# A change to a kernel

A Trainium2 kernel in raw Bass. Each change is traced through the code before it is run; then its result is given, and at the end why.

## The inputs

From the reference program:

~~~python
D_MODEL = 1024
BATCH = 1
SEQ = 1024
DEPTH = 2
GRID_W = 64
N_META = 16
EPS = 1e-6
ATTN_HEADS = 8
ATTN_KV_HEADS = 2
HEAD_DIM = 128
KV_REP = ATTN_HEADS // ATTN_KV_HEADS
ROPE_AXIS_DIM = HEAD_DIM // 2
ROPE_THETA = 10000.0
Q_BLOCK = 128
ATTN_WIDTH = ATTN_HEADS * HEAD_DIM
KV_WIDTH = ATTN_KV_HEADS * HEAD_DIM
S5_WIDTH = D_MODEL
S5_GROUP = 16
S5_GROUPS = S5_WIDTH // S5_GROUP
S5_STATE = 64
EVEN_IN_WIDTH = 2 * ATTN_WIDTH + 2 * KV_WIDTH + 2 * S5_WIDTH
EVEN_SPLITS = (ATTN_WIDTH, ATTN_WIDTH + KV_WIDTH, ATTN_WIDTH + 2 * KV_WIDTH,
               2 * ATTN_WIDTH + 2 * KV_WIDTH, 2 * ATTN_WIDTH + 2 * KV_WIDTH + S5_WIDTH)
MLSTM_WIDTH = 2 * D_MODEL
MLSTM_HEADS = 8
MLSTM_HEAD_V = MLSTM_WIDTH // MLSTM_HEADS
MLSTM_HEAD_QK = MLSTM_HEAD_V // 2
CONV_W = 5
CHUNK = 64
PAD_FRONT = CHUNK - N_META
NEG_BIG = -1e9
N_EVEN = (DEPTH + 1) // 2
N_ODD = DEPTH // 2
kernel_name = 'hybrid_attn_s5_mlstm_encoder'
~~~

The reference program's inputs, by name, type and shape:

~~~text
x: float32 [1, 1024, 1024]
meta_tokens: float32 [16, 1024]
norm_pre: float32 [2, 1024]
norm_post: float32 [2, 1024]
w_in_even: float32 [1, 1024, 4608]
q_norm: float32 [1, 128]
k_norm: float32 [1, 128]
ssm_a_re: float32 [1, 2, 64, 64]
ssm_a_im: float32 [1, 2, 64, 64]
ssm_log_dt: float32 [1, 2, 64]
ssm_b_re: float32 [1, 2, 64, 64, 16]
ssm_b_im: float32 [1, 2, 64, 64, 16]
ssm_c_re: float32 [1, 2, 64, 16, 64]
ssm_c_im: float32 [1, 2, 64, 16, 64]
ssm_d: float32 [1, 1024]
w_glu: float32 [1, 1024, 1024]
b_glu: float32 [1, 1024]
w_out_even: float32 [1, 2048, 1024]
w_in_odd: float32 [1, 1024, 4096]
conv_w: float32 [1, 5, 2048]
conv_b: float32 [1, 2048]
w_q: float32 [1, 8, 256, 128]
w_k: float32 [1, 8, 256, 128]
w_v: float32 [1, 8, 256, 256]
w_igate: float32 [1, 2, 2048, 8]
b_igate: float32 [1, 2, 8]
w_fgate: float32 [1, 2, 2048, 8]
b_fgate: float32 [1, 2, 8]
w_ogate: float32 [1, 2048, 2048]
b_ogate: float32 [1, 2048]
head_norm: float32 [1, 2048]
mlstm_skip: float32 [1, 2048]
w_out_odd: float32 [1, 2048, 1024]
~~~

## The kernel

This version passes the check below. Parts that the changes do not touch are left out, as marked.

~~~python
from contextlib import ExitStack, contextmanager
import math
import numpy as np
import concourse.bass as bass
from concourse import mybir
D = 1024
L = 1040
META = 16
P = 128
KC = D // P
HEADS, KV, HD = 8, 2, 128
G, GP, NS = 64, 16, 64
T = P // GP
CH = L // T
GB = 8
W2 = 2048
MH, MV, MK = 8, 256, 128
# ... lines 18 to 27 left out
PIECES = [(0, 264), (264, 512), (776, 264)]
# ... lines 29 to 41 left out
class Signal:
    def __init__(self, sem, per=1, credit=0):
        self.sem, self.per, self.credit = sem, per, credit
    def start(self, eng):
        eng.sem_inc(self.sem, self.credit)
    def wait(self, eng, i, k):
        eng.wait_ge(self.sem, i * self.per + (k + self.credit))
class Steps:
    def __init__(self, eng, sem):
        self.eng, self.sem, self.n, self.base = eng, sem, 0, 0
    def __call__(self, instruction):
        instruction.then_inc(self.sem, 1)
        self.n += 1
        self.eng.wait_ge(self.sem, self.base + self.n)
# ... lines 56 to 61 left out
    def loop(self, count, per):
        before = self.n
        with self.eng.Fori(0, count) as i:
            self.n, self.base = 0, i * per + before
            yield i
            assert self.n == per, (self.n, per)
        self.n, self.base = before + count * per, 0
def trunk(nc, a, out):
    outer = ExitStack()
    Stage.finished = []
    with outer:
# ... lines 73 to 76 left out
        d = dict(
# ... lines 78 to 82 left out
            tab=dram("tab", G // GB, P, 2, 2, GB // 2 * T * GP),
# ... lines 84 to 90 left out
        given = dict(w=room[:, 0:2 * D].rearrange("p (b n) -> p b n", b=2),
                     x=[room[:, 2 * D + q * 2 * FIRST_COLS:2 * D + (q + 1) * 2 * FIRST_COLS].rearrange(
                         "p (k m) -> p k m", k=2) for q in range(4)],
                     w_loaded=[low.sem(f"w_loaded{b}") for b in range(2)],
                     x_loaded=[low.sem(f"x_loaded{b}") for b in range(4)],
                     raw=room[:, 0:2 * KC * P].rearrange("p (b k n) -> p b k n", b=2, k=KC))
# ... lines 97 to 101 left out
        with ExitStack() as even:
# ... lines 103 to 106 left out
            gates_stored = [se.sem(f"gates_stored{b}") for b in range(2)]
# ... lines 108 to 120 left out
                t["Z"] = Stage(nc, with_z).sb("Z", [P, CH + 1, 2, G])
# ... lines 122 to 126 left out
            given["ready"] = [[], [(glu_stored[b].sem, glu_stored[b].credit + 16 * (KC // 2)) for b in range(2)]]
        with ExitStack() as with_h:
            sh = Stage(nc, with_h)
            h = [sh.sb(n, [P, KC, L], F32R) for n in ("h_hi", "h_lo")]
            units, count = odd_units()
# ... lines 132 to 146 left out
            given["ready"] = [[(hh_stored[b], 16 * count) for b in range(2)] for count in (KC // 2, KC)]
# ... lines 148 to 150 left out
class Stage:
    count = 0
# ... lines 153 to 155 left out
    def sb(self, name, shape, dtype=F32):
        Stage.count += 1
        return self.stack.enter_context(self.nc.sbuf_tensor(f"{name}_{Stage.count}", shape, dtype))
    def ps(self, name, columns):
        Stage.count += 1
        return self.stack.enter_context(self.nc.psum_tensor(f"{name}_{Stage.count}", [P, columns], F32))
    def sem(self, name):
        Stage.count += 1
        self.sems.append(self.nc.alloc_semaphore(f"{name}_{Stage.count}"))
        return self.sems[-1]
    def flag(self, name, per=1, credit=0):
        return Signal(self.sem(name), per, credit)
# ... lines 168 to 181 left out
def constants(nc, top, a, c):
    NA = sum(n for _, n in COLS_A)
    c["ident"] = top.sb("ident", [P, P])
# ... lines 185 to 188 left out
    with stage(nc) as s:
        ra, rb = s.sb("ra", [P, P]), s.sb("rb", [P, P])
        pt = s.ps("pt", 512)
        loaded, turned = s.sem("params_loaded"), s.sem("turned")
        with nc.Block() as block:
            @block.sync
            def _(sp):
                sp.dma_start(c["ident"][:, :], a["ident"]).then_inc(loaded, 16)
                at = 0
                for name, n in COLS_A:
                    c[name] = at
                    sp.dma_start(ra[at:at + n, :], a[name].rearrange("(r p) -> r p", p=P)).then_inc(loaded, 16)
                    at += n
                sp.dma_start(rb[0:CONV * 16, :], a["conv_w"].rearrange("w (r p) -> (w r) p", p=P)).then_inc(loaded, 16)
            @block.vector
            def _(dve):
                nc.vector.memset(c["ones"][:, :], 1.0)
                nc.vector.memset(c["eps"][:, :], EPS)
                dve.wait_ge(turned, 1)
# ... lines 208 to 212 left out
            def _(pe):
                pe.wait_ge(loaded, 16 * (len(COLS_A) + 2))
                nc.tensor.transpose(pt[:, 0:NA], ra[0:NA, :], c["ident"][0:NA, 0:NA])
                nc.tensor.transpose(pt[:, 128:128 + CONV * 16], rb[0:CONV * 16, :],
                                    c["ident"][0:CONV * 16, 0:CONV * 16]).then_inc(turned, 1)
    a_cols = c["cols_a"]
    c["col"] = lambda name, i: a_cols[:, c[name] + i:c[name] + i + 1]
class Weights:
    def __init__(self, nc, s, units, raw, loaded, tiles=None):
# ... lines 222 to 224 left out
        self.raw, self.loaded = raw, loaded
        self.hi, self.lo = s.sb("w_hi", [P, 2, KC, P], F32R), s.sb("w_lo", [P, 2, KC, P], F32R)
        self.split = s.flag("w_split", per=2 * units, credit=4)
        self.used = s.flag("w_used", per=units, credit=2)
        self.steps = s.sem("split_steps")
    def load(self, sp, i, u, source):
        self.split.wait(sp, i, 2 * (u - 1))
        half = self.tiles[u] // 2
        for part in range(2):
            tiles = slice(part * half, (part + 1) * half)
            sp.dma_start(self.raw[:, u % 2, tiles, :], source[:, tiles, :]).then_inc(self.loaded[u % 2][part], 16)
    def split_all(self, gp, turns, ones):
        self.split.start(gp)
        do = Steps(gp, self.steps)
        with do.loop(turns, 2 * self.units) as i:
            for u in range(self.units):
                b, half = u % 2, self.tiles[u] // 2
                for part in range(2):
                    gp.wait_ge(self.loaded[b][part], i * (8 * self.units) + 16 * (u // 2 + 1))
                    if part == 0:
                        self.used.wait(gp, i, u - 1)
                    tiles = slice(part * half, (part + 1) * half)
                    hi, lo, raw = self.hi[:, b, tiles], self.lo[:, b, tiles], self.raw[:, b, tiles]
                    one = ones[:, 0:1].unsqueeze(2).broadcast_to([P, half, P])
                    do(self.nc.gpsimd.tensor_tensor(hi, raw, one, ALU.mult))
                    self.nc.gpsimd.tensor_tensor(lo, raw, hi.bitcast(F32), ALU.subtract).then_inc(self.split.sem, 1)
    def product(self, pe, i, u, region, x, first=True, last=True, between=None):
        b, kc = u % 2, self.tiles[u]
        for k in range(kc):
            if k % (kc // 2) == 0:
                self.split.wait(pe, i, 2 * u + 1 + k // (kc // 2))
            hi, lo = x(k)
            for w, z in ((self.hi, lo), (self.hi, hi), (self.lo, hi)):
                for off, n in PIECES:
                    ins = self.nc.tensor.matmul(region[:, PO + off:PO + off + n], w[:, b, k, :], z[:, off:off + n],
                                                start=(first and k == 0 and w is self.hi and z is lo),
                                                stop=(last and k == kc - 1 and w is self.lo))
            if between is not None and k < kc - 1:
                between(k)
        ins.then_inc(self.used.sem, 1)
        return ins
def pair(x):
    return lambda k: (x[0][:, k, :], x[1][:, k, :])
ROWS = []
# ... lines 269 to 275 stand in the diff
        sp.dma_start(dst[0:META - off, :], a["meta_tokens"][off:META, :]).then_inc(sem, 16)
        sp.dma_start(dst[META - off:m, :], a["x"][0:off + m - META, :]).then_inc(sem, 16)
        return 32
    sp.dma_start(dst[0:m, :], a["x"][off - META:off - META + m, :]).then_inc(sem, 16)
    return 16
def project_rows(nc, a, d, c, w_out, cat, layer, tiles, given, stored, out=None, h=None, then=None, then_sums=None):
    HK, SL, HQ = KC, 3, 2
    NQ = HK // HQ
    NTL = len(tiles)
    groups = [tiles[g:g + SL] for g in range(0, NTL, SL)]
    NG = len(groups)
    W = max(sum(m for _, m in g) for g in groups)
    more = h is not None
    NORMS = 2 if more else 1
    with stage(nc) as s:
        x = h if more else [s.sb(n, [P, HK, L], F32R) for n in ("x_hi", "x_lo")]
        w = [s.sb(n, [P, HK, D], F32R) for n in ("w_hi", "w_lo")]
        wr = given["w"]
        xr = given["x"] + [s.sb("x_raw", [P, HQ, W]) for q in range(len(given["x"]), NQ)]
        part = early = s.sb("part", [P, 2, D])
        resid, y = s.sb("resid", [P, 2, D]), s.sb("y", [P, 2, D])
        sq = wr[:, 0, :]
        gain = s.sb("gain", [P, NORMS, D])
        stat = s.sb("stat", [P, NTL, NORMS, 3])
        if then:
            slot = [then_sums[:, b * 1024:(b + 1) * 1024] for b in range(2)] + [s.ps("slot2", 1024)]
        else:
            slot = [s.ps(f"slot{b}", 1024) for b in range(SL)]
        turn = s.ps("turn", 1024)
        wl = given["w_loaded"]
        wh_done, wl_done, w_used = s.sem("w_hi_done"), s.sem("w_lo_done"), s.sem("w_used")
        xl = given["x_loaded"]
        xh_done, xl_done = s.sem("x_hi_done"), s.sem("x_lo_done")
        summed = s.sem("tile_summed")
# ... lines 310 to 314 left out
        scaled, turned = s.sem("rows_scaled"), s.sem("rows_turned")
# ... lines 316 to 323 left out
        with nc.Block() as block:
            @block.sync
            def _(sp):
# ... lines 327 to 333 left out
                def load_w(at):
                    if at >= 2:
                        sp.wait_ge(wl_done, 2 * (at - 1))
                    sp.dma_start(wr[:, at % 2, :], wv[at]).then_inc(wl[at % 2], 16)
                for sem, count in given["ready"][0]:
                    sp.wait_ge(sem, count)
# ... lines 340 to 352 left out
                for j in range(NORMS):
                    name, at = (("norm_post", layer), ("norm_pre", layer + 1))[j]
                    sp.dma_start(gain[:, j, :], a[name][at * D:(at + 1) * D].unsqueeze(0).broadcast_to([P, D])
                                 ).then_inc(gain_loaded, 16)
                for sem, count in given["ready"][1]:
                    sp.wait_ge(sem, count)
# ... lines 359 to 370 left out
                def fetch(t):
                    off, m = tiles[t]
                    b = t % 2
                    if not more and t == 0:
                        for sem, count in given["res_ready"]:
                            sp.wait_ge(sem, count)
                    sp.wait_ge(part_stored[b], 16 * len(range(b, NTL, 2)))
                    if t >= 2:
# ... lines 379 to 382 left out
                        sp.wait_ge(stored[b], 16 * (t // 2))
# ... lines 384 to 390 left out
                for t, (off, m) in enumerate(tiles):
                    sp.wait_ge(made, t + 1)
                    dst = d["res"][off:off + m, :] if more else out[off - META:off - META + m, :]
                    sp.dma_start(dst, resid[0:m, t % 2, :]).then_inc(stored[t % 2], 16)
                    if t + 2 < NTL:
                        fetch(t + 2)
                if not more:
                    sp.wait_ge(stored[0], 16 * ((NTL + 1) // 2))
                    sp.wait_ge(stored[1], 16 * (NTL // 2))
            @block.gpsimd
            def _(gp):
                for at in range(2 * HK):
                    if at == HK // 2:
                        for sem, count in given["ready"][1]:
                            gp.wait_ge(sem, count)
                    gp.wait_ge(wh_done, at + 1)
                    for n in range(2):
                        cols = slice(n * 512, n * 512 + 512)
                        nc.gpsimd.tensor_tensor(w[1][:, at % HK, cols], wr[:, at % 2, cols],
                                                w[0][:, at % HK, cols].bitcast(F32), ALU.subtract).then_inc(wl_done, 1)
# ... lines 411 to 415 left out
            def _(pe):
# ... lines 417 to 430 left out
                def turn_rows(t):
# ... lines 432 to 435 left out
                    for k in range(KC):
# ... lines 437 to 439 left out
                        if k % 4 == 3:
                            ins.then_inc(turned, 1)
# ... lines 442 to 452 left out
                for hf in range(2):
                    for k in range(1 - hf, HK):
                        pe.wait_ge(xl_done, hf * NG * HK + k + 1)
                        pe.wait_ge(wl_done, 2 * (hf * HK + k + 1))
                        for t in range(SL):
# ... lines 458 to 460 left out
                            if k == HK - 1:
                                ins.then_inc(summed, 1)
                    for t in range(SL, NTL):
# ... lines 464 to 469 left out
                        ins.then_inc(summed, 1)
# ... lines 471 to 481 left out
            def _(act):
                def w_hi(hf, k):
                    at = hf * HK + k
                    act.wait_ge(wl[at % 2], 16 * (at // 2 + 1))
                    if hf:
                        if k < HK - 1:
                            act.wait_ge(w_used, k + 1)
                        else:
                            act.wait_ge(summed, NTL)
                    nc.scalar.activation(w[0][:, k, :], wr[:, at % 2, :], ACT.Copy).then_inc(wh_done, 1)
                def x_hi(hf, g, ks=range(HK)):
                    off, n = group_cols(g)
                    for k in ks:
                        if k % HQ == 0:
                            act.wait_ge(xl[k // HQ], 16 * (hf * NG + g + 1))
                            if hf and k == 0:
                                act.wait_ge(summed, min((g + 1) * SL, NTL))
                        nc.scalar.activation(x[0][:, k, off:off + n], xr[k // HQ][:, k % HQ, 0:n], ACT.Copy).then_inc(xh_done, 1)
                def part_copy(t):
                    m = tiles[t][1]
                    act.wait_ge(summed, t + 1)
                    if t >= 2:
                        act.wait_ge(part_stored[t % 2], 16 * (t // 2))
                    for n in range(2):
                        cols = slice(n * 512, n * 512 + 512)
                        nc.scalar.activation(part[0:m, t % 2, cols], slot[t % SL][0:m, cols],
                                             ACT.Copy).then_inc(part_copied, 1)
# ... lines 509 to 517 left out
                def split_h(t):
                    off, m = tiles[t]
                    for n in range(2):
                        act.wait_ge(turned, 2 * t + n + 1)
                        nc.scalar.activation(h[0][:, 4 * n:4 * n + 4, off:off + m],
                                             turn[:, 512 * n:512 * n + 4 * m].rearrange("p (k t) -> p k t", k=4),
                                             ACT.Copy).then_inc(hi_done, 1)
# ... lines 525 to 555 left out
            def _(dve):
                v = nc.vector
                do = Steps(dve, steps)
                for hf in range(2):
                    for g in range(NG):
                        off, n = group_cols(g)
                        for k in range(HK):
                            dve.wait_ge(xh_done, (hf * NG + g) * HK + k + 1)
                            v.tensor_tensor(x[1][:, k, off:off + n], xr[k // HQ][:, k % HQ, 0:n],
                                            x[0][:, k, off:off + n].bitcast(F32), ALU.subtract).then_inc(xl_done, 1)
# ... lines 566 to 570 left out
                def make(t):
                    off, m = tiles[t]
                    b = t % 2
                    dve.wait_ge(summed, NTL + t + 1)
                    dve.wait_ge(tile_loaded[b], loads_until(t))
                    if more and t >= 2:
                        dve.wait_ge(turned, 2 * t - 2)
                    for n in range(2):
                        cols = slice(n * 512, n * 512 + 512)
                        v.tensor_tensor(y[0:m, b, cols], slot[(NTL + t) % SL][0:m, cols], early[0:m, b, cols],
                                        ALU.add).then_inc(added, 1)
# ... lines 582 to 584 left out
                    v.tensor_tensor(resid[0:m, b, :], y[0:m, b, :], resid[0:m, b, :], ALU.add).then_inc(made, 1)
# ... lines 586 to 589 left out
                def lower(t):
                    off, m = tiles[t]
                    for n in range(2):
                        dve.wait_ge(hi_done, 2 * t + n + 1)
                        v.tensor_tensor(h[1][:, 4 * n:4 * n + 4, off:off + m],
                                        turn[:, 512 * n:512 * n + 4 * m].rearrange("p (k t) -> p k t", k=4),
                                        h[0][:, 4 * n:4 * n + 4, off:off + m].bitcast(F32),
                                        ALU.subtract).then_inc(lo_done, 1)
# ... lines 598 to 602 left out
def s5_tensors(s, room):
    t = {}
    t["B"] = room[:, 0:2 * G * GP].rearrange("p (q g n) -> p q g n", q=2, g=G)
    at = 2 * G * GP
    for name in ("pw_in", "pw_out"):
# ... lines 608 to 615 left out
LN2_HI, LN2_LO = 0.693359375, -2.12194440e-4
PI2_A, PI2_B = 6.28125, 0.0019350051879882812
PI2_C = 2 * math.pi - PI2_A - PI2_B
GIVEN_LOADS = 16 * (6 + T)
def load_given(eng, a, given):
    loaded = given["loaded"]
    for r in range(2):
        rows = slice(r * NS, (r + 1) * NS)
        for q, part in enumerate(("re", "im")):
            eng.dma_start(given["a"][:, q, rows], a["ssm_a_" + part][r]).then_inc(loaded, 16)
        eng.dma_start(given["log_dt"][rows, :],
                      a["ssm_log_dt"][r:r + 1, :].broadcast_to([NS, G])).then_inc(loaded, 16)
    for j in range(T):
        eng.dma_start(given["d"][:, j, :], a["ssm_d"].rearrange("(g p) -> g p", p=GP)).then_inc(loaded, 16)
def load_matrices(eng, a, given):
    for r in range(2):
        rows = slice(r * NS, (r + 1) * NS)
        for q, part in enumerate(("re", "im")):
            eng.dma_start(given["b"][rows, q, :, :],
                          a["ssm_b_" + part][r].rearrange("g n p -> n g p")).then_inc(given["b_loaded"], 16)
            eng.dma_start(given["c"][:, q, :, rows],
                          a["ssm_c_" + part][r].rearrange("(k g) q n -> (g q) k n", k=KC)).then_inc(given["c_loaded"], 16)
def complex_table(eng, do, out, tmp, pw, x, sign, groups=GB):
    v, tt = eng, eng.tensor_tensor
    def p(q):
        return pw[:, q].rearrange("p s g -> p g s").unsqueeze(3).broadcast_to([P, groups, T, GP])
    def y(q):
        return x[:, q].unsqueeze(2).broadcast_to([P, groups, T, GP])
    do.free(tt(tmp[:, 0], p(0), y(0), ALU.mult))
    do(tt(tmp[:, 1], p(1), y(1), ALU.mult))
    do(tt(out[:, 0], tmp[:, 0], tmp[:, 1], ALU.subtract))
    do.free(tt(tmp[:, 0], p(0), y(1 if sign > 0 else 2), ALU.mult))
# ... lines 648 to 750 stand in the diff
    with do.loop(CH // 2, 6) as i:
        for b in range(2):
            now = t["Z"][:, bass.ds(i * 2 + b, 1), :, :]
            nxt = t["Z"][:, bass.ds(i * 2 + (b + 1), 1), :, :].rearrange("p k q g -> p (k q) g")
            gp.sem_inc(turns, 1)
            do(tt(tmp[:, :, :, :], now.broadcast_to([P, 2, 2, G]),
                  t["step"][:, :, :].rearrange("p (o q) g -> p o q g", o=2), ALU.mult))
            do(tt(nxt, nxt, tmp[:, :, 0, :], ALU.add))
            gp.sem_inc(turns, 1)
            do(tt(nxt, nxt, tmp[:, :, 1, :], ALU.add))
TABLE_STEPS = 4 + 2 * 6
def s5_outputs(nc, a, c, d, t, vt, given, heads_stored):
    BACK = (T - 1) * GP
    K = 2 * BACK + GP
    HALF = GB // 2
    NB = G // GB
    with stage(nc) as s:
        us = s.sb("us", [P, 2, GB, CH])
        apart = s.sb("b_apart", [P, 2, 2, GB, 32 + GP])
        diag = s.sb("diag", [GP, G, GP])
        table = s.sb("tab", [P, 4, 2, GB, T, GP])
        kt = s.sb("kt", [32 + GP, GB, K])
        toe = s.sb("toe", [P, 2, GB, P])
        rhs = s.sb("rhs", [P, 2, GB, 2, CH])
        ys = vt[:, :, :, :].rearrange("p t n f -> p (t n f)")[:, 0:2 * GB * CH].rearrange("p (b g c) -> p b g c", b=2, g=GB)
        ends = [s.ps(f"lags{b}", 512) for b in range(2)]
        zero = [s.ps(f"lag_zero{b}", 512) for b in range(2)]
        yp = [s.ps(f"yp{b}", 512) for b in range(4)]
        u_loaded = [s.sem(f"u_loaded{b}") for b in range(2)]
        tab_loaded, set_apart = [s.sem(f"table_loaded{b}") for b in range(4)], s.sem("b_set_apart")
        first_half = s.sem("first_half_loaded")
# ... lines 782 to 787 left out
        uv = d["u"].rearrange("s p g c -> (s p) g c")
        yv = d["y"].rearrange("g p s c -> s p g c")
        ydone = d["y"].rearrange("(j g) p s c -> j (g p) (s c)", j=KC)
        with nc.Block() as block:
            @block.sync
            def _(sp):
                def load_u(n):
                    if n >= 2:
                        sp.wait_ge(done, (n - 1) * GB)
                    sp.dma_start(us[:, n % 2, :, :], uv[:, n * GB:(n + 1) * GB, :]).then_inc(u_loaded[n % 2], 16)
# ... lines 798 to 805 left out
                def load_table(n):
                    if n >= 4:
                        sp.wait_ge(done, (n - 3) * GB)
                    if n == 0:
                        for half in range(2):
                            sp.dma_start(table[:, 0, :, half * HALF:(half + 1) * HALF].rearrange("p q g s f -> p q (g s f)"),
                                         d["tab"][0][:, :, half, :]).then_inc((first_half, tab_loaded[0])[half], 16)
                        return
                    sp.dma_start(table[:, n % 4].rearrange("p q g s f -> p (q g s f)"),
                                 d["tab"][n].rearrange("p q h x -> p (q h x)")).then_inc(tab_loaded[n % 4], 16)
# ... lines 816 to 822 left out
                def load_y(n):
                    sp.wait_ge(y_stored[n % 2], 16 * T * (n // 2 + 1))
                    if n >= 4:
                        sp.wait_ge(lag, 2 * NB)
                    sp.dma_start(given["y"][n], ydone[n]).then_inc(given["y_loaded"][n], 16)
                for n in range(2, NB):
                    windows(n)
                    load_u(n)
                    if n + 2 < NB:
# ... lines 832 to 834 left out
                load_y(NB - 3)
                glu = a["w_glu"].rearrange("(k p) n -> p k n", p=P)
                for b in range(2):
                    for part in range(2):
                        k = slice(part * KC // 2, (part + 1) * KC // 2)
                        sp.dma_start(given["raw"][:, b, k, :], glu[:, k, b * P:(b + 1) * P]
                                     ).then_inc(given["raw_loaded"][b][part], 16)
                sp.wait_ge(y_copied, NB * GB)
                for j in range(1, T, 2):
                    sp.dma_start(yv[j][:, G - GB:G, :], ys[j * GP:(j + 1) * GP, (NB - 1) % 2, :, :]
                                 ).then_inc(y_stored[(NB - 1) % 2], 16)
            @block.vector
            def _(dve):
                v = nc.vector
                do = Steps(dve, steps)
                f, r = slice(0, NS), slice(NS, P)
                def set_b_apart(n):
                    g = slice(n * GB, (n + 1) * GB)
                    if n >= 2:
                        dve.wait_ge(lag, 2 * (n - 1))
                    v.tensor_copy(apart[f, n % 2, :, :, 0:GP], t["B"][f, :, g, :])
                    v.tensor_copy(apart[r, n % 2, :, :, 32:32 + GP], t["B"][r, :, g, :]).then_inc(set_apart, 1)
# ... lines 857 to 859 left out
                do(v.tensor_tensor(diag[:, :, :], t["skip"][0:GP, :].unsqueeze(2).broadcast_to([GP, G, GP]),
                                   c["ident"][0:GP, 0:GP].unsqueeze(1).broadcast_to([GP, G, GP]), ALU.mult))
# ... lines 862 to 880 left out
                for b in range(2):
                    dve.wait_ge(heads_stored[b], 16 * HEADS)
# ... lines 883 to 890 left out
            def _(pe):
                flat = "p t q -> p (t q)"
                def lags(n):
                    for m in range(GB):
                        h, at = m // HALF, m % HALF
                        if m == 0:
# ... lines 897 to 899 left out
                            else:
                                pe.wait_ge(tab_loaded[n % 4], 16 * (n // 4 + 1))
                        if n == 0 and m == HALF:
                            pe.wait_ge(tab_loaded[0], 16)
# ... lines 904 to 907 left out
                            nc.tensor.matmul(zero[h][0:GP, at * GP:(at + 1) * GP], t["B"][:, q, n * GB + m, :],
                                             t["C"][:, 2 * q, n * GB + m, :], start=(q == 0), stop=(q == 1))
# ... lines 910 to 938 left out
            def _(gp):
                rows = slice(NS, P)
                gp.wait_ge(set_apart, 2)
                for b in range(2):
                    gp.wait_ge(heads_stored[b], 16 * HEADS)
# ... lines 944 to 973 left out
class UnitWeights:
    def __init__(self, nc, s, tiles, buffers=2):
# ... lines 976 to 978 left out
        self.loaded = [[s.sem(f"w_loaded{b}{part}") for part in range(2)] for b in range(2)]
        self.split, self.hi_done = s.sem("w_split"), s.sem("w_hi_done")
        self.piece_done = s.sem("piece_done")
    def load(self, sp, u, source):
        half = self.tiles[u] // 2
        for part in range(2):
# ... lines 985 to 987 left out
            sp.dma_start(self.raw[:, u % 2, tiles, :], source[:, tiles, :]).then_inc(self.loaded[u % 2][part], 16)
    def split_half(self, gp, u, part, ones):
        half = self.tiles[u] // 2
        gp.wait_ge(self.loaded[u % 2][part], 16 * (u // 2 + 1))
# ... lines 992 to 998 left out
        self.nc.gpsimd.tensor_tensor(lo, raw, hi.bitcast(F32), ALU.subtract).then_inc(self.split, 1)
    def step(self, pe, u, j, k, bank, x, first=True, last=True):
# ... lines 1001 to 1019 left out
def front(nc, a, c, d, h, t, kr, vt, g_stored):
    NB, NTL, NP = 3, len(ROWS), len(PIECES)
# ... lines 1022 to 1042 left out
    with stage(nc) as s:
# ... lines 1044 to 1053 left out
        more = s.sb("table", [P, 2 * HG * T * GP])
# ... lines 1055 to 1073 left out
        loaded = [s.sem(f"rows_loaded{b}") for b in range(NB)]
        gain_loaded = s.sem("gain_loaded")
        squared, rooted = s.sem("squares_summed"), s.sem("root_done")
        scaled, turned = s.sem("rows_scaled"), s.sem("rows_turned")
# ... lines 1078 to 1089 left out
        tabled, tab_stored = s.sem("table_built"), [s.sem(f"table_stored{b}") for b in range(2)]
        steps = s.sem("dve_steps")
        win = a["w_in_even"].rearrange("(k p) n -> p k n", p=P)
        uv = d["u"].rearrange("s p g c -> g p s c")
# ... lines 1094 to 1099 left out
        with nc.Block() as block:
            @block.sync
            def _(sp):
# ... lines 1103 to 1106 left out
                def load_rows_of(n):
                    if n >= NB:
                        sp.wait_ge(scaled, n - NB + 1)
# ... lines 1110 to 1118 left out
                sp.dma_start(gain, a["norm_pre"][0:D].unsqueeze(0).broadcast_to([P, D])).then_inc(gain_loaded, 16)
# ... lines 1120 to 1126 left out
                def store_tables(u):
                    for n in made_after[u]:
                        sp.wait_ge(tabled, n + 1)
                        kind, m = jobs[n]
                        sp.dma_start(d["tab" if kind == "out" else "tab_in"][m // 2, :, :, m % 2, :], tabs[n % 2].rearrange("p (q x) -> p q x", q=2)).then_inc(tab_stored[n % 2], 16)
# ... lines 1132 to 1154 left out
            def _(pe):
                def turn(n):
                    m = ROWS[n][1]
                    pe.wait_ge(scaled, n + 1)
                    for k in range(KC):
                        if n and k % 4 == 0:
                            pe.wait_ge(hi_done, 2 * n - 1 + k // 4)
                            pe.wait_ge(lo_done, 2 * n - 1 + k // 4)
                        ins = nc.tensor.transpose(bank[k // 4][:, (k % 4) * m:(k % 4 + 1) * m],
                                                  y[0:m, n % 2, k * P:(k + 1) * P], c["ident"][0:m, 0:m])
                        if k % 4 == 3:
                            ins.then_inc(turned, 1)
# ... lines 1167 to 1215 left out
                for n, one in enumerate(rest):
                    if n == 6:
# ... lines 1218 to 1220 left out
                            nc.tensor.transpose(bank[0][:, q * G:(q + 1) * G], a_in[:, q, :], c["ident"][0:G, 0:G])
                        nc.tensor.transpose(bank[0][:, 2 * G:3 * G], d_rows[:, :, :].rearrange("g s p -> g (s p)"),
                                            c["ident"][0:G, 0:G]).then_inc(a_turned, 1)
# ... lines 1224 to 1235 left out
            def _(act):
                def split_h(n):
                    off, m = ROWS[n]
                    for b in range(2):
                        act.wait_ge(turned, 2 * n + b + 1)
                        nc.scalar.activation(h[0][:, 4 * b:4 * b + 4, off:off + m],
                                             bank[b][:, 0:4 * m].rearrange("p (k t) -> p k t", k=4),
                                             ACT.Copy).then_inc(hi_done, 1)
                def piece(u, p):
# ... lines 1245 to 1249 left out
                    if kind == "u":
                        if p == 0 and u >= 2:
                            act.wait_ge(u_stored[b], 16 * GB * (u // 2))
                        nc.scalar.activation(st[:, b, :, off // T:(off + m) // T].rearrange("p s c -> p c s"),
                                             src.rearrange("p (c s) -> p c s", s=T), ACT.Copy).then_inc(read, 1)
                        if p == NP - 1:
                            act.wait_ge(*reads(u, p))
                            for g in range(GB):
                                act.dma_start(uv[u * GB + g], st[g * GP:(g + 1) * GP, b, :, :]).then_inc(u_stored[b], 16)
                    elif kind in "kq":
# ... lines 1260 to 1270 left out
                        act.sem_inc(read, 1)
# ... lines 1272 to 1350 left out
            def _(dve):
# ... lines 1352 to 1376 left out
                def tt(o, i0, i1, op):
                    do(v.tensor_tensor(o, i0, i1, op))
# ... lines 1379 to 1445 left out
                    do.free(v.tensor_copy(t["pw_in"][f, e, :, :], pw[f, T - 1 - e, :, :]))
                    do.free(v.tensor_copy(t["pw_in"][r, e, :, :], pw[r, e, :, :]))
# ... lines 1448 to 1500 left out
                def build(n):
# ... lines 1502 to 1508 left out
                    power, x, sign = ("pw_out", "C", -1) if kind == "out" else ("pw_in", "B", 1)
# ... lines 1510 to 1522 left out
def heads(nc, c, d, kr, vt, t, gates_stored, stored):
    REP = HEADS // KV
    NU, NB = 2 * HEADS, 3
# ... lines 1526 to 1534 left out
        at = (n + 2) * NT + (NT * (i + 1) - 1) // PARTS[n % 2][2]
# ... lines 1536 to 1545 left out
    with stage(nc) as s:
        qf = s.sb("q", [P, L])
        q = s.sb("q_hi", [P, L], F32R), s.sb("q_lo", [P, L], F32R)
        sb = s.sb("prob", [P, NB, NT, WIDE])
# ... lines 1550 to 1558 left out
        tt, found, sp_done = s.sem("maximum_turned"), s.sem("maximum_found"), s.sem("maximum_spread")
# ... lines 1560 to 1569 left out
        with nc.Block() as block:
            @block.sync
            def _(sp):
                def load_q(n):
                    cols = columns(n, 1)
# ... lines 1575 to 1577 left out
                def load_gate(n):
                    cols = columns(n, 1)
# ... lines 1580 to 1590 left out
                for n in range(NU):
                    if n + 4 < NU:
                        load_q(n + 4)
                    cols = columns(n, 1)
# ... lines 1595 to 1685 left out
            def _(act):
                def leading(n):
                    cols = columns(n, 1)
# ... lines 1689 to 1700 left out
                def power(n, j):
# ... lines 1702 to 1731 left out
            def _(dve):
                v = nc.vector
                do = Steps(dve, steps)
                def rest(n):
                    cols = columns(n, 1)
# ... lines 1737 to 1891 left out
def odd_units():
# ... lines 1893 to 1898 left out
    count = len(units)
# ... lines 1900 to 1902 left out
def conv_gates(nc, a, c, d, h, weights, listed, count, raw, sz0, sums, kt_stored, res_stored):
    EDGE = CONV // 2
    N = NT - 1
    F, B = slice(0, MH), slice(32, 40)
    units = listed[0:count]
    at = {unit: u for u, unit in enumerate(units)}
    with stage(nc) as s:
# ... lines 1910 to 1938 left out
        with nc.Block() as block:
# ... lines 1940 to 2028 left out
            def _(act):
# ... lines 2030 to 2074 left out
                for u, (kind, i, b) in enumerate(units):
                    p = MH if kind == "z" else i
                    first, second = kind in "xz" and b == 0, kind in "xz" and b == 1
# ... lines 2078 to 2202 left out
def mlstm_z(nc, a, c, d, h, weights, units, first, hs, raw, sz0, kt_stored, sz_stored, cz_stored):
    LS, WS, FLOOR = 0, 1, 2
    R = 40
    F, B = slice(0, MH), slice(32, 40)
# ... lines 2207 to 2213 left out
    with stage(nc) as s:
# ... lines 2215 to 2217 left out
        cols = s.sb("cols", [P, NT, 3, 64])
# ... lines 2219 to 2250 left out
        root_done, scaled, turned = s.sem("root_done"), s.sem("h_scaled"), s.sem("h_turned")
# ... lines 2252 to 2280 left out
        with nc.Block() as block:
# ... lines 2282 to 2362 left out
            def _(pe):
# ... lines 2364 to 2413 left out
                def turn(j, n):
                    pe.wait_ge(scaled, 3 * j + n + 1)
                    for t in GROUPS[n]:
                        m = TILES[t][1]
                        for f in range(2):
                            if t < N:
                                dst = hp[:, f * 1024 + t * P:f * 1024 + (t + 1) * P]
                            else:
                                dst = kq[:, f * m:(f + 1) * m]
                            last = nc.tensor.transpose(dst, hs[0:m, t, f * P:(f + 1) * P], c["ident"][0:m, 0:m])
                    last.then_inc(turned, 1)
# ... lines 2425 to 2603 left out
            def _(dve):
# ... lines 2605 to 2613 left out
                def add(j, n, dst, src, t, r):
# ... lines 2615 to 2754 left out
    at = {unit: first + u for u, unit in enumerate(order)}
# ... lines 2756 to 2866 left out
def rope_swap():
    swap = np.zeros((HD, HD), np.float32)
    half = HD // 4
    for f in range(HD):
        first = f % (2 * half) < half
# ... lines 2872 to 2909 left out
~~~

## The check

Each version is built for the chip and then run in the instruction-level simulator with its race detector on. The run must end, and the outputs must be finite and agree with the reference within bounds. A version can fail by a data race, a semaphore race, a deadlock, NaN or inf, wrong values, a read of memory that it has not written, or a refusal by the build. The simulator fills memory that was never written with NaN and refuses most reads of bytes that still belong to an earlier tile.

## Change 1, to the kernel above

~~~diff
--- before.py
+++ after.py
@@ -269,7 +269,7 @@
 for _m in (112, 112, 128, 112, 112, 128, 112, 112, 112):
     ROWS.append((sum(n for _, n in ROWS), _m))
 FIRST_COLS = 352
-EARLY = 2
+EARLY = 3
 LAST_ROWS = [(META + i * P, P) for i in range((L - META) // P)]
 def load_rows(sp, a, dst, off, m, sem):
     if off < META:
@@ -648,103 +648,127 @@
     do(tt(tmp[:, 1], p(1), y(0), ALU.mult))
     return tt(out[:, 1], tmp[:, 0], tmp[:, 1], ALU.add if sign > 0 else ALU.subtract)
 def s5_states(nc, c, d, t, gates_stored):
+    NB, HB, TB = G // GB, GB // 2, 4
+    def act_copies(nb, m):
+        return m < 2 or (m == 2 and nb % 2 == 0)
     with stage(nc) as s:
-        us = s.sb("us", [P, G, CH])
-        table = s.sb("tab", [P, 2, 2, GB, T, GP])
+        us = s.sb("us", [P, G // 2, CH])
+        table = s.sb("tab", [P, TB, 2, GB, T, GP])
         tmp = s.sb("tmp", [P, 2, GB, T, GP])
-        wl = s.sb("w_in", [P, GB, 2, P])
-        tp = [s.ps(f"tp{b}", 512) for b in range(2)]
+        wl = s.sb("w_in", [P, 2, GB, 2, P])
+        tp = [s.ps(f"tp{m}", 512) for m in range(4)]
         zp = [s.ps(f"zp{b}", 512) for b in range(4)]
         loaded = [s.sem(f"u_loaded{b}") for b in range(2)]
         tab_loaded = [s.sem(f"table_half{half}_loaded") for half in range(2)]
-        built = s.flag("table_built")
-        turned = s.flag("turned", per=4, credit=8)
-        copied = s.flag("weights_copied", per=4, credit=4)
-        summed = s.flag("summed", per=GB, credit=GB)
-        stored = s.flag("stored", per=GB, credit=GB)
+        built = s.sem("table_built")
+        turned = s.sem("turned")
+        copied = [s.sem(f"weights_copied{m}") for m in range(4)]
+        summed, stored = s.sem("summed"), s.sem("stored")
         steps = s.sem("dve_steps")
         uv = d["u"].rearrange("s p g c -> (s p) g c")
+        def copy_weights(eng, copy, nb, m):
+            eng.wait_ge(turned, 4 * nb + m + 1)
+            if nb >= 2:
+                eng.wait_ge(summed, GB * (nb - 2) + 2 * m + 2)
+            copy(wl[:, nb % 2, 2 * m:2 * m + 2, :, :].rearrange("p g q m -> p (g q m)"),
+                 tp[m][:, :]).then_inc(copied[m], 1)
         with nc.Block() as block:
             @block.sync
             def _(sp):
-                for n in range(G // GB):
+                for n in range(NB):
                     if n < EARLY:
-                        if n:
-                            for half in range(2):
+                        for half in range(2):
+                            if n:
                                 sp.wait_ge(tab_loaded[half], 16 * n)
-                        if n >= 2:
-                            sp.wait_ge(turned.sem, turned.per * (n - 1) + turned.credit)
-                        for half in range(2):
-                            g = slice(half * GB // 2, (half + 1) * GB // 2)
-                            sp.dma_start(table[:, n % 2, :, g].rearrange("p q g s f -> p q (g s f)"),
+                            sp.dma_start(table[:, n, :, half * HB:(half + 1) * HB].rearrange("p q g s f -> p q (g s f)"),
                                          d["tab_in"][n][:, :, half, :]).then_inc(tab_loaded[half], 16)
                     if n >= 2:
                         sp.wait_ge(loaded[n % 2], 16 * (n // 2))
-                    g = slice(n * GB, (n + 1) * GB)
-                    sp.dma_start(us[:, g, :], uv[:, g, :]).then_inc(loaded[n % 2], 16)
+                    if n >= NB // 2:
+                        sp.wait_ge(summed, GB * (n - NB // 2 + 1))
+                    g, at = slice(n * GB, (n + 1) * GB), n % (NB // 2) * GB
+                    sp.dma_start(us[:, at:at + GB, :], uv[:, g, :]).then_inc(loaded[n % 2], 16)
             @block.vector
             def _(dve):
                 do = Steps(dve, steps)
+                tt = nc.vector.tensor_tensor
+                def table_step(n, i):
+                    g = slice(n * GB, (n + 1) * GB)
+                    q, second = divmod(i, 3)
+                    if i == 0 and n >= TB:
+                        dve.wait_ge(turned, 4 * (n - TB + 1))
+                    if second == 2:
+                        do(tt(table[:, n % TB, q], tmp[:, 0], tmp[:, 1], ALU.add if q else ALU.subtract))
+                        if q:
+                            dve.sem_inc(built, 1)
+                        return
+                    power = t["pw_in"][:, :, second, g].rearrange("p s g -> p g s").unsqueeze(3)
+                    x = t["B"][:, second ^ q, g, :].unsqueeze(2)
+                    do(tt(tmp[:, second], power.broadcast_to([P, GB, T, GP]), x.broadcast_to([P, GB, T, GP]), ALU.mult))
                 do.free(nc.vector.memset(t["Z"][:, 0, :, :], 0.0))
-                with do.loop((G // GB - EARLY) // 2, 12) as i:
-                    for b in range(2):
-                        n = i * 2 + b + EARLY
-                        turned.wait(dve, n, -4)
-                        g = bass.ds(n * GB, GB)
-                        do(complex_table(nc.vector, do, table[:, b], tmp,
-                                         t["pw_in"][:, :, :, g].rearrange("p s q g -> p q s g"),
-                                         t["B"][:, :, g, :], 1))
-                        dve.sem_inc(built.sem, 1)
+                def some_steps(first, count):
+                    for at in range(first, min(first + count, 6 * (NB - EARLY))):
+                        table_step(EARLY + at // 6, at % 6)
+                for nb in range(NB):
+                    for m in range(4):
+                        if nb:
+                            some_steps(5 * nb + m, 1)
+                        if not act_copies(nb, m):
+                            copy_weights(dve, nc.vector.tensor_copy, nb, m)
+                    if nb:
+                        some_steps(5 * nb + 4, 1)
+                    else:
+                        some_steps(0, 5)
             @block.tensor
             def _(pe):
-                turned.start(pe)
-                summed.start(pe)
                 f, r = slice(0, NS), slice(NS, P)
-                for nb in range(G // GB):
-                    b = nb % 2
-                    if nb >= EARLY:
-                        built.wait(pe, nb - EARLY, 1)
-                    for m in range(4):
-                        if nb < EARLY and m % 2 == 0:
-                            pe.wait_ge(tab_loaded[m // 2], 16 * (nb + 1))
-                        copied.wait(pe, nb, m - 1)
-                        for n in range(4):
-                            g, q = 2 * m + n // 2, n % 2
-                            last = nc.tensor.transpose(tp[m % 2][:, n * P:(n + 1) * P],
-                                                       table[:, b, q, g].rearrange("p s q -> p (s q)"), c["ident"][:, :])
-                        last.then_inc(turned.sem, 1)
-                    copied.wait(pe, nb, 4)
-                    pe.wait_ge(loaded[b], 16 * (nb // 2 + 1))
+                def turn(nb, m):
+                    if nb < EARLY:
+                        pe.wait_ge(tab_loaded[m // 2], 16 * (nb + 1))
+                    else:
+                        pe.wait_ge(built, nb - EARLY + 1)
+                    if nb:
+                        pe.wait_ge(copied[m], nb)
+                    for n in range(4):
+                        g, q = 2 * m + n // 2, n % 2
+                        last = nc.tensor.transpose(tp[m][:, n * P:(n + 1) * P],
+                                                   table[:, nb % TB, q, g].rearrange("p s q -> p (s q)"), c["ident"][:, :])
+                    last.then_inc(turned, 1)
+                for m in range(4):
+                    turn(0, m)
+                for nb in range(NB):
+                    pe.wait_ge(loaded[nb % 2], 16 * (nb // 2 + 1))
                     for g in range(GB):
-                        stored.wait(pe, nb, g - 3)
+                        n = GB * nb + g
+                        pe.wait_ge(copied[g // 2], nb + 1)
+                        if n >= 4:
+                            pe.wait_ge(stored, n - 3)
                         for q in range(2):
                             cols = slice(q * CH, (q + 1) * CH)
-                            nc.tensor.matmul(zp[g % 4][f, cols], wl[:, g, q, f], us[:, nb * GB + g, :],
+                            nc.tensor.matmul(zp[n % 4][f, cols], wl[:, nb % 2, g, q, f], us[:, n % (G // 2), :],
                                              start=True, stop=True)
-                            last = nc.tensor.matmul(zp[g % 4][r, cols], wl[:, g, q, r], us[:, nb * GB + g, ::-1],
+                            last = nc.tensor.matmul(zp[n % 4][r, cols], wl[:, nb % 2, g, q, r], us[:, n % (G // 2), ::-1],
                                                     start=True, stop=True)
-                        last.then_inc(summed.sem, 1)
+                        last.then_inc(summed, 1)
+                        if g % 2 and nb + 1 < NB:
+                            turn(nb + 1, g // 2)
             @block.scalar
             def _(act):
-                copied.start(act)
-                stored.start(act)
+                def copy(out, given):
+                    return nc.scalar.activation(out, given, ACT.Copy)
                 for b in range(2):
                     act.wait_ge(gates_stored[b], 16 * HEADS)
-                with act.Fori(0, G // GB // 2) as i:
-                    for b in range(2):
-                        nb = i * 2 + b
-                        for m in range(4):
-                            turned.wait(act, nb, m + 1)
-                            summed.wait(act, nb, 2 * m + 2 - GB)
-                            nc.scalar.activation(wl[:, 2 * m:2 * m + 2, :, :].rearrange("p g q m -> p (g q m)"),
-                                                 tp[m % 2][:, :], ACT.Copy).then_inc(copied.sem, 1)
-                        for g in range(GB):
-                            summed.wait(act, nb, g + 1)
-                            gg = bass.ds(nb * GB + g, 1)
-                            nc.scalar.activation(
-                                t["Z"][:, 1:CH + 1, :, gg].rearrange("p c q g -> p q (c g)"),
-                                zp[g % 4][:, 0:2 * CH].rearrange("p (q c) -> p q c", q=2),
-                                ACT.Copy).then_inc(stored.sem, 1)
+                for m in range(4):
+                    if act_copies(0, m):
+                        copy_weights(act, copy, 0, m)
+                for n in range(G):
+                    nb, g = divmod(n, GB)
+                    act.wait_ge(summed, n + 1)
+                    nc.scalar.activation(t["Z"][:, 1:CH + 1, :, n:n + 1].rearrange("p c q g -> p q (c g)"),
+                                         zp[n % 4][:, 0:2 * CH].rearrange("p (q c) -> p q c", q=2),
+                                         ACT.Copy).then_inc(stored, 1)
+                    if g % 2 and nb + 1 < NB and act_copies(nb + 1, g // 2):
+                        copy_weights(act, copy, nb + 1, g // 2)
 def s5_scan(nc, gp, t, tmp, steps, turns):
     do = Steps(gp, steps)
     tt = nc.gpsimd.tensor_tensor
~~~

### Trace

1. Hunks in order.
   - `EARLY` goes from 2 to 3, so three `tab_in` blocks come from DRAM.
   - `us` shrinks to 32 group slots, `table` grows to 4 slots, `wl` to 2 slots, and `tp` to 4 banks.
   - `built`, `turned`, `copied[m]`, `summed` and `stored` become plain counters.
   - sync gets new guards for `us` reuse.
   - vector builds tables in single steps (`table_step`) and also copies some weights.
   - tensor turns block nb+1 between the products of block nb.
   - scalar is unrolled and copies only where `act_copies` holds.

2. Space. CH = 130. `us` = 32·130·4 = 16640 B, `table` = 4·8192 = 32768, `tmp` = 8192, `wl` = 16384, together 73984 B. The old sum was 33280+16384+8192+8192 = 66048, so growth is 7936 B. The tiles of `s5_outputs` sum to 8320+6144+4096+32768+7680+8192+16640 = 83840 B. `s5_outputs` also takes `t` and `vt`, but whether the same outer tiles are live around it is in left-out lines. The full total cannot be formed, but nothing printed shows an overflow. PSUM is 4 `tp` plus 4 `zp` = 8 banks, the same count as `s5_outputs` (2+2+4).

3. Table arithmetic, by hand.
   - i=0: `tmp[0]` = power 0 × B[0]. i=1: `tmp[1]` = power 1 × B[1]. i=2: subtract into q=0.
   - i=3: `second ^ q` = 1, so power 0 × B[1]. i=4: power 1 × B[0]. i=5: ADD into q=1.
   - This is `complex_table` with sign 1. Shapes: `pw_in[:, :, second, g]` is [P,8,8], turned to g s and given a fourth axis. `t["B"][:, q, g, :]` is [P,8,16] with an axis at 2. Both broadcast to [P,8,8,16], and both SBUF operands start at partition 0.
   - `do` waits for completion after every step, so `tmp` is not read early, and `dve.sem_inc(built, 1)` follows a completed write.

4. Do the steps cover all tables? nb=0 runs 0–4, nb=1 runs 5–9, nb=2 runs 10–14, and nb=5 runs 25–29. The bound 6·5 = 30 stops the rest. Table 3 is built at step 5, table 4 at 11, table 5 at 17, table 6 at 23, table 7 at 29. Block 3 is first turned during PE's nb=2, and by then DVE needs only block 0's turns to reach step 5. Table 7 is needed during PE's nb=6, and step 29 ends DVE's nb=5. No cycle appears here.

5. Reuse of `table` slots. n=4 writes slot 0 after `turned` ≥ 4, which means block 0 is fully turned. n=5 waits for 8, n=6 for 12, n=7 for 16. Slot 3 at n=3 is fresh. The loaded blocks 0, 1, 2 occupy distinct slots, so removing the old `turned` guard on sync for n ≥ 2 loses nothing.

6. DMA semaphores. For each half, load 1 is issued after 16 and load 2 after 32. PE waits for 16, 32, 48, so no wait can be filled by a mixture. `loaded[b]` is serialized by `16 * (n // 2)`. `us` wraps at n=4: the wait is `summed` ≥ 8, so groups 0–7 are consumed. At n=7 it is 32, and groups 24–31 are consumed. PE reads `n % 32`, matching `at`.

7. `tp` and `wl` rings. `turn(nb, m)` waits `copied[m]` ≥ nb before overwriting `tp[m]`. The copy waits `turned` ≥ 4nb+m+1. For nb=2, m=3 it also waits `summed` ≥ 8, so groups 6 and 7 of block 0 are done with slot 0. Matmuls complete in program order, so the increment on the last one covers both. PE waits `copied[g // 2]` ≥ nb+1 before reading `wl`. At nb=7, g=7 it needs 8 increments of `copied[3]`, and DVE makes all eight.

8. `copied[2]` has two writers: scalar on even blocks, vector on odd. Can increments overtake? Vector's increment for block 1 waits `turned` ≥ 7, which PE raises only after seeing `copied[2]` ≥ 1. Each later increment repeats that chain, so the increments are ordered.

9. Results. `zp[n % 4]` is reused after `stored` ≥ n−3, so at n=4 group 0 is stored. Scalar reads after `summed` ≥ n+1. Between, PE and the copying engines are on different banks. Scalar's nb=0 copies are m = 0, 1, 2. After group 1 it copies (1,0), which PE turns right after group 1 with `copied[0]` ≥ 1 already seen. At nb=1, vector copies m=2 and m=3, in PE's order. PE in turn does not need group stores later than four back. No deadlock results.

10. Operand forms. `tensor_copy` reads one full fp32 bank and writes 512 contiguous fp32 of SBUF. Matmul destinations and the reversed `us` view are as before.

11. What about `gates_stored`? Scalar waits for both before it writes `wl` or `Z`. Formerly scalar was the only writer of `wl`. Now vector writes `wl[:, 0, 6:8]` for (nb, m) = (0, 3), after only `turned` ≥ 4. That depends on table loads alone, so no chain reaches `gates_stored`. Later vector copies follow PE work that needed scalar's copies, so they are ordered.

12. Could a gate store still be reading those bytes? The piece lies at 57600+6144 = 63744 to 65792 from the start of the stage, inside the old `wl` range 57856–66048. The new `us`, `table` and `tmp` end at 57600, inside the old unguarded 57856. So only this one vector write moves from guarded to unguarded. The placement of the gate staging in `front` is in left-out lines, so an overlap is not shown. The wait may equally protect `Z`, which scalar alone still writes above row 0.

13. `EARLY` = 3 in `front`: the job list, `made_after` and the size of `tab_in` are left out. The printed store indexes `m // 2` and `m % 2`, which fits any count.

14. The printed synchronization, arithmetic and capacities close. The riskiest new access is vector's first `wl` copy, whose data dependence is closed by `eng.wait_ge(turned, 4 * nb + m + 1)`. Its relation to outstanding gate stores is the residual risk, a possible race, followed by the unformed space total. The forecast is a pass with moderate confidence.

Verdict before the run: it passes the check (chance of passing: 68 in 100).

### Result

The version failed with a data race.

~~~text
RaceCondition: Single-core race (core 0)
WRITE(tmp_116) without proper synchronization with prior op READ(work_62) that updates gates_stored0_43 to 128, but this WRITE only waited on gates_stored0_43 >= 112. The prior op is SDMA packets on HWDGE queue of Activation (qActDynamicHW) engines 0,1,2,3,4,5,6,7,8,9,10,11,12,13,14,15 (#86 on engine 0).
Prior Instruction I-4380 : ACT DMACopy wait:S[gated_108]>=45 out=[dt.float32@ga_d_set+931840:[[1040, 128], [1, 1040]]] in=[dt.float32@work_62_set+5200:[[7280, 128], [1, 1040]]] queue=qActDynamicHW mode=Copy oob_is_err=True cce_op=AluOpType.bypass single_packet=False ant_dge_precooked=True  update:S[gates_stored0_43]+=16
Current Instruction I-5380 : DVE TensorTensor out=[dt.float32@tmp_116_set:[[2048, 128], [1, 1024]]] in=[dt.float32@room_11_set+2072:[[4864, 128], [1, 8], [128, 8], [0, 16]], dt.float32@room_11_set+384:[[4864, 128], [16, 8], [0, 8], [1, 16]]] op=AluOpType.mult  update:S[dve_steps_138]++1
~~~

## Trying a fix

Steps 11 and 12 saw vector lose its link to `gates_stored`, but wrongly confined it to `wl`. The message's write is `tmp_116` in I-5380, vector's first table multiply. The prior read is the scalar-queue store I-4380 from `work_62`, which raises `gates_stored0_43` to 128 = 16 * HEADS; vector is known to be past only 112. Formerly `turned.wait(dve, n, -4)` needed all of block 0 turned; its third turn needed a scalar copy, made after scalar's two waits. With four `tp` banks, block 0 turns without any copy, so `turned` >= 4 guards neither `some_steps(0, 5)` nor copy (0, 3). Vector must wait itself on both semaphores, before its first copy and step; one place covers `tmp`, its table slots and `wl`.

~~~diff
--- before.py
+++ after.py
@@ -707,4 +707,6 @@
                     do(tt(tmp[:, second], power.broadcast_to([P, GB, T, GP]), x.broadcast_to([P, GB, T, GP]), ALU.mult))
                 do.free(nc.vector.memset(t["Z"][:, 0, :, :], 0.0))
+                for b in range(2):
+                    dve.wait_ge(gates_stored[b], 16 * HEADS)
                 def some_steps(first, count):
                     for at in range(first, min(first + count, 6 * (NB - EARLY))):
~~~

Vector now passes 128 on both gate semaphores before any `tmp`, `table` or `wl` write. Scalar already waits for the same counts, whose stores were issued earlier, so no cycle arises and no space is added. The early sync loads end at byte 41216 of the stage, within the 49664 that the old sync loads used. Left-out producers of `tab_in` and the larger `wl`, reaching byte 73984, could still hide a second fault; a pass is likely. Chance of passing: 86 in 100.

The patched version passed the check.

The run confirms that vector's wait for both gate counts closes the reported race; the patched version was not run on a chip. This cures the fault. It gives up the overlap of vector's first copy and table steps with late gate stores. The second semaphore's wait was not tested alone. "Vector must wait itself" is too strong: a wait on tensor before block 0's turns would also reach vector through `turned`.

## Why change 1 failed

The deciding rule: an engine's write to bytes that an earlier DMA reads has to be ordered after that DMA's completion, here by vector's own wait for the full completion count or through other engines. The Trainium skill's DMA page says that only the full increment means that all the data has landed. Before the change, vector's early `turned` wait carried this order from scalar. Engines run independently, so on a chip the store could pick up products instead of gates (not run).

The trace in hindsight. Step 12 went wrong. It called everything below 57856 B "the old unguarded" range. Only `us` and `table`, up to 33280 + 16384 = 49664 B, were written there by unguarded loads. The next 8192 B were `tmp`, which vector wrote behind `turned.wait(dve, n, -4)`. Following that wait through `copied.wait(pe, nb, m - 1)` to scalar shows the guard.

The new `tmp`, at 49408 to 57600 B, lost it. So "only this one vector write moves from guarded to unguarded" is false. Step 5 stopped at "Slot 3 at n=3 is fresh", which covers neither `tmp` nor the earlier owner of the space.

Step 11 rightly found that vector's copy for (0, 3) lost its order after the gate stores, though "no chain reaches `gates_stored`" holds only for the full count: the message puts vector past 112 of 128. The patched version orders that copy too. Step 14 was false in saying that the printed synchronization closes: it kept the right semaphore only as a residual risk, tied to the weight copy rather than to `tmp`.

To carry over. When a rewrite drops a semaphore wait at the start of a stage that reuses memory, follow that wait through the other engines to what it guarded transitively, and check each engine's first write to every buffer against DMAs of the earlier stage that may still read.
